# A change to a kernel

A Trainium2 kernel in raw Bass. Each change is traced through the code before it is run; then its result is given, and at the end why.

## The inputs

From the reference program:

~~~python
D_MODEL = 1024
BATCH = 1
SEQ = 512
DEPTH = 1
CHUNK = 64
N_META = 16
Q_BLOCK = 128
HEAD_DIM = 64
N_HEADS_FOX = 8
N_HEADS_SB = 8
WIDTH_FOX = N_HEADS_FOX * HEAD_DIM
WIDTH_SB = N_HEADS_SB * HEAD_DIM
D_FF = 2816
CONV_WIDTH = 3
EPS = 1e-6
SPLIT_SIZES = (WIDTH_FOX, WIDTH_FOX, WIDTH_FOX, N_HEADS_FOX,
               WIDTH_SB, WIDTH_SB, WIDTH_SB, D_MODEL, D_MODEL)
PROJ_WIDTH = sum(SPLIT_SIZES)
SPLIT_POINTS = tuple(sum(SPLIT_SIZES[:i + 1]) for i in range(len(SPLIT_SIZES) - 1))
PLE_DIM = 256
GLA_HEADS = 4
GLA_DK = 128
GLA_DV = 256
GLA_LOWRANK = 16
GLA_TAU = 16.0
GLA_CHUNK = 64
DSA_HEADS = 8
DSA_LATENT = 128
IDX_HEADS = 8
IDX_DIM = 64
TOPK_MAX = 256
REL_BUCKETS = 32
REL_MAX_DIST = 128
IN_SIZES = (
    GLA_HEADS * GLA_DK,
    GLA_HEADS * GLA_DK,
    GLA_HEADS * GLA_DV,
    GLA_HEADS * GLA_DV,
    GLA_LOWRANK,
    DSA_HEADS * DSA_LATENT,
    DSA_LATENT,
    IDX_HEADS * IDX_DIM,
    IDX_DIM,
    IDX_HEADS,
    2 * D_MODEL,
)
def setup_inputs(seed=0):
    out = dict(first_inputs(seed))
    for name, value in second_inputs(seed + 1).items():
        if name != "x":
            out[name + "_2"] = value
    return out
def setup_inputs(seed=0):
    import zlib
    import numpy as np
    out = dict(_drawn_inputs(seed))
    spreads = {}
    factors = {'conv_b': 3.174,
     'ffn1_norm_2': 4.269,
     'mix_norm_2': 2.676,
     'gla_alpha_b_2': 7.122,
     'gla_out_norm_2': 6.235,
     'ckv_norm_2': 8.0,
     'ffn2_norm_2': 5.075,
     'ple_norm_2': 8.0}
    for name, (base, spread) in spreads.items():
        noise = np.random.default_rng([zlib.crc32(name.encode()), seed]).standard_normal(out[name].shape)
        drawn = base * np.exp(spread * noise) if base else spread * noise
        out[name] = __import__('jax').numpy.asarray(drawn.astype(out[name].dtype))
    for name, factor in factors.items():
        out[name] = (out[name] * factor).astype(out[name].dtype)
    return out
~~~

## The kernel

This version passes the check below. Parts that the changes do not touch are left out, as marked.

~~~python
import math
from contextlib import ExitStack
import numpy as np
import concourse.bass as bass
from concourse import mybir
F32 = mybir.dt.float32
F32R = mybir.dt.float32r
I32 = mybir.dt.int32
ALU = mybir.AluOpType
ACT = mybir.ActivationFunctionType
AX = mybir.AxisListType
P = 128
D = 1024
KC = D // P
META = 16
SEQ = 512
T1 = SEQ + META
HALF = T1 // 2
BANK = 512
FF = 2816
FC = FF // P
# ... lines 22 to 29 left out
U_O = U_GATES + 8
U_WOUT = U_O + 4
U_UP = U_WOUT + 4
U_DOWN = U_UP + FC
U_END1 = U_DOWN + FC // 2
U_F1I = U_END1
U_F1O = U_F1I + FC
U_GQK = U_F1O + FC // 2
# ... lines 38 to 45 left out
U_DSAO = U_MG2 + 4
U_MIXO = U_DSAO + 4
U_F2I = U_MIXO + 4
# ... lines 49 to 52 left out
(G_PRE, G_MIX, G_FFN, G_POST, G_F1, G_MIX2, G_GLA, G_F2, G_PLE, G_FIN) = range(0, 80, 8)
# ... lines 54 to 58 left out
C_N = C_BF + 1
# ... lines 60 to 62 left out
    def up(self, ins):
        ins.then_inc(self.sem, 1)
        self.n += 1
        return self.n
    def wait(self, value=None):
        self.eng.wait_ge(self.sem, self.turn + (self.n if value is None else value))
    def enter(self, turns_done, per_turn):
        self.first, self.per = self.n, per_turn
# ... lines 71 to 77 left out
    both = [np.stack(cut[i:i + 2]) for i in range(0, len(cut), 2)]
# ... lines 79 to 135 left out
def build(nc, wstream, h0, fw, cvec, alpha_w, rel_bias, p2, ident_c, masks_c, gmask_c, onehot_c, out):
    n_units = wstream.shape[0]
    with ExitStack() as ctx:
        signals = {}
        def sig(name):
            if name not in signals:
                signals[name] = ctx.enter_context(nc.semaphore(name))
            return signals[name]
        place = {"at": 16512}
        def at(name, shape, dt=F32, offset=None):
            size = int(np.prod(shape[1:])) * 4
            if offset is None:
                offset = place["at"]
                place["at"] += (size + 31) // 32 * 32
            return nc.alloc_sbuf_tensor_at(name, list(shape), dt, offset=offset)
# ... lines 151 to 155 left out
        xhi = at("xhi", [P, KC, T1], F32R)
        xlo = at("xlo", [P, KC, T1], F32R)
        arena = place["at"]
# ... lines 159 to 162 left out
        cv = at("cv", [P, C_N])
# ... lines 164 to 167 left out
        temp = place["at"]
# ... lines 169 to 174 left out
        one_col = small[:, 0:1]
        neg_col = small[:, 1:2]
        eps_col = small[:, 2:3]
        ps = ctx.enter_context(nc.psum_tensor("ps", [P, 8 * BANK], F32))
        regions = ps[:].rearrange("p (r c) -> p r c", c=2 * BANK)
        LO = BANK - HALF
        def chunks1(b, n=2):
            return regions[:, 2 * b:2 * b + n, LO:LO + T1]
        def bank(i, n=1):
            return ps[:, i * BANK:(i + n) * BANK]
# ... lines 185 to 206 left out
        att = temp + 4 * T1 + 64
# ... lines 208 to 212 left out
        nident_r = at("nident_r", [P, P], F32R, offset=att + 16 * T1 + 5632)
        fox_p = [at(f"fox_p{i}", [P, T1], offset=gates_at + 4 * T1 * (11 + i)) for i in range(4)]
        assert 4 * T1 + 64 + 16 * T1 + 6144 <= room, room
# ... lines 216 to 221 stand in the diff
        mix = at("mix", [P, KC, SEQ], offset=x_at)
        x2hi = at("x2hi", [P, KC, SEQ], F32R, offset=x_at)
        x2lo = at("x2lo", [P, KC, SEQ], F32R, offset=x_at + 4 * KC * SEQ)
        sq = [at(f"sq{i}", [P, T1], offset=temp + 4 * T1 * i) for i in range(2)]
        nt = [at(f"nt{i}", [P, T1], offset=temp + 4 * T1 * (2 + i)) for i in range(3)]
        sq_sum = at("sq_sum", [P, T1], offset=temp + 4 * T1 * 8)
        root = [at(f"root{i}", [P, T1], offset=temp + 4 * T1 * (5 + i)) for i in range(3)]
        hhi = at("hhi", [P, FC, SEQ], F32R, offset=arena)
        hlo = at("hlo", [P, FC, SEQ], F32R, offset=arena + 4 * FC * SEQ)
# ... lines 231 to 236 stand in the diff
        outb = [at(f"outb{i}", [P, D], offset=arena + 4 * KC * SEQ + 4096 * i) for i in range(4)]
        assert room >= 19008, room
# ... lines 239 to 278 left out
        myh = at("myh", [P, 8, SEQ], F32R, offset=arena + 49152)
        myl = at("myl", [P, 8, SEQ], F32R, offset=arena + 65536)
        dt_ = [at(f"dt{i}", [P, 2, SEQ], offset=temp + 4096 * i) for i in range(2)]
# ... lines 282 to 300 left out
        SBI = [None]
# ... lines 302 to 337 left out
            return bank(4 + x)[:, 0:P * (FOX[n][1] + 1)]
        def fox_item(n, x):
# ... lines 340 to 345 stand in the diff
            return slice(64 * x, 64 * x + 64)
        def sb_width(n):
            return BANK if SBI[n] is not None else 5 * 64
        def stick_places(n, to):
# ... lines 350 to 356 left out
            every = to[:, c, 0:SEQ].rearrange("p (a b) -> p a b", b=2 * P)[:, :, 0:P]
# ... lines 358 to 368 left out
        def norm_places(n):
            T, at_ = NORMS[n]
            if T == T1:
                scale = regions[:, at_, LO:LO + T1]
                return scale, [slice(0, HALF), slice(HALF, T1)]
            return bank(at_), [slice(0, SEQ)]
# ... lines 375 to 383 stand in the diff
            sp.dma_start(cv[:], cvec).then_inc(sig("gains_in"), 16)
# ... lines 385 to 397 left out
        def _(pool):
# ... lines 399 to 413 left out
            with pool.Fori(1, n_units // 2) as i:
                for b in range(2):
# ... lines 416 to 418 left out
                    low_part(b, 3).then_inc(sig("lo_done"), 1)
# ... lines 420 to 426 stand in the diff
        def _(act):
# ... lines 428 to 434 left out
            def hi_of(u):
                if u < n_units:
                    weights_hi(u % 2, u // 2, u < 2)
            def rsqrt_of(total, share):
# ... lines 439 to 441 left out
                nc.scalar.activation(y, total, ACT.Ln, bias=eps_col, scale=share).then_inc(sig("log_done"), 1)
                act.wait_ge(sig("log_done"), n + 1)
                nc.scalar.activation(y, y, ACT.Exp, scale=-0.5).then_inc(sig("root_done"), 1)
# ... lines 445 to 478 stand in the diff
                rsqrt_of(norm_places(n)[0], 1.0 / D)
# ... lines 480 to 612 left out
            for m in range(8):
# ... lines 614 to 619 left out
                act.wait_ge(sig("y_sum"), m + 1)
# ... lines 621 to 629 stand in the diff
                act.wait_ge(sig("gate_ready"), i + (done + 1))
                if not first:
                    act.wait_ge(sig("prod"), i + done)
                return func(i)
            def conv_gate(i):
                nc.scalar.activation(gact[:], cg[:], ACT.Gelu_apprx_tanh).then_inc(sig("gate_act"), 1)
            def hidden_hi(i, unit0, done):
                b = (unit0 + 1) % 2
# ... lines 638 to 652 stand in the diff
                def silu(i):
                    nc.scalar.activation(gact[:], cg[:], ACT.Silu).then_inc(sig("gate_act"), 1)
                hi_of(unit0 + 2)
                hi_of(unit0 + 3)
                folded_root(n)
                act.wait_ge(sig("gate_ready"), done + 1)
                silu(0)
                act.wait_ge(sig("prod"), done + 1)
                nc.scalar.copy(hhi[:, 0:2, :], cvl[:]).then_inc(sig("hid_hi"), 1)
                with act.Fori(1, FC // 2) as i:
                    hidden_act(i, False, unit0, done, silu)
                    hidden_hi(i, unit0, done)
                for u in range(unit0 + FC, unit0 + FC + FC // 2 - 1):
                    hi_of(u + 2)
            swiglu(U_F1I, 1, 4)
            squares(hview, SEQ, lambda k: act.wait_ge(sig("down_evac"), KC + k + 1), U_GQK + 1)
            act.wait_ge(sig("unit_done"), U_GQK)
            act.dma_start(bucket[:], onehot_c).then_inc(sig("aux_in"), 16)
            act.dma_start(relb[:], rel_bias).then_inc(sig("aux_in"), 16)
# ... lines 672 to 678 stand in the diff
                    act.wait_ge(sig("evac2"), u - U_GQK)
            def side_out(u0, c, dst, src, func, scale=1.0):
# ... lines 681 to 787 left out
            for n in range(ND + 3):
# ... lines 789 to 801 left out
                if 0 <= m < ND:
# ... lines 803 to 816 stand in the diff
            raw_x(G_PLE, "down_evac", lambda k: 2 * KC + k + 1)
            hi_of(U_PLEG + 1)
# ... lines 819 to 828 left out
            nc.scalar.preload_act_table_set("natural_log_exp_and_others")
# ... lines 830 to 836 stand in the diff
                                     ).then_inc(sig("fin_ready"), 1)
            act.wait_ge(sig("total_done"), 9)
# ... lines 839 to 845 left out
        def _(dve):
# ... lines 847 to 849 left out
            def add_square(n, k):
# ... lines 851 to 857 stand in the diff
                n = roots[0]
# ... lines 859 to 873 left out
                step.wait()
                return y
            def norm():
# ... lines 877 to 896 stand in the diff
                return vec.tensor_tensor(dst, pair(src), scale, ALU.mult)
            def make_x(view, gain, T, base, xh=xhi, xl=xlo):
                scale = norm()
                for k in range(KC + 1):
                    if k < KC:
                        if k >= 3:
                            dve.wait_ge(sig("x_ready"), base + k - 2)
                        vec.scalar_tensor_tensor(out=nt[k % 3][:, 0:T], in0=view(k),
                                                 scalar=cv[:, gain + k:gain + k + 1], in1=scale,
                                                 op0=ALU.mult, op1=ALU.mult).then_inc(sig("nt_ready"), 1)
                    if k >= 1:
                        dve.wait_ge(sig("xhi_ready"), base + k)
                        vec.tensor_tensor(xl[:, k - 1, 0:T], nt[(k - 1) % 3][:, 0:T],
                                          xh[:, k - 1, 0:T].bitcast(F32), ALU.subtract
                                          ).then_inc(sig("x_ready"), 1)
            def add_normed(gain, T, first_token, base, mix, low=None):
                scale = norm()
                for k in range(KC + 1):
# ... lines 915 to 920 left out
                    if k >= 1:
                        step.wait(step.n - (1 if k < KC else 0))
                        hk = h[:, k - 1, first_token:first_token + T]
                        vec.tensor_tensor(hk, hk, nt[(k - 1) % 3][:, 0:T], ALU.add
                                          ).then_inc(sig("res_ready"), 1)
                    if low is not None and k >= 2:
# ... lines 927 to 933 stand in the diff
            dve.wait_ge(sig("gains_in"), 16)
            for k in range(KC):
                dve.wait_ge(sig("xhi_ready"), k + 1)
# ... lines 937 to 1086 left out
            for n in range(SB_STEPS):
# ... lines 1088 to 1100 left out
                if n < NS:
                    for x in range(2):
                        dve.wait_ge(sig("sb_l"), sb_item(n, x))
                        if n >= 1:
                            dve.wait_ge(sig("sb_acc"), sb_item(n - 1, x))
# ... lines 1106 to 1111 stand in the diff
            for m in range(8):
                if m % 2 == 0:
# ... lines 1114 to 1123 left out
                dve.wait_ge(sig("y_evac"), m + 1)
                vec.tensor_tensor(t0[:], t0[:], t1[:], ALU.add).then_inc(sig("y_sum"), 1)
# ... lines 1126 to 1146 stand in the diff
                            ins = vec.tensor_scalar(dst[:, c, :], src, wcol, bcol, ALU.mult, ALU.add)
                        else:
                            step.wait(step.n - 1)
                            ins = vec.scalar_tensor_tensor(out=dst[:, c, :], in0=src, scalar=wcol,
                                                           in1=dst[:, c, :], op0=ALU.mult, op1=ALU.add)
                        if tap == 2 and c == 1:
                            ins.then_inc(sig(done), 1)
                        else:
# ... lines 1155 to 1168 stand in the diff
                vec.tensor_tensor(cvl[:], cvl[:], gact[:], ALU.mult).then_inc(sig("prod"), 1)
                dve.wait_ge(sig("prod"), i + 1)
# ... lines 1171 to 1178 left out
            for m in range(KC):
                if m < KC - 1:
# ... lines 1181 to 1193 stand in the diff
                    gate, value = (2, 3) if first else (unit0 % 2, 1 - unit0 % 2)
                    dve.wait_ge(sig("unit_done"), i * 2 + (unit0 + 1))
# ... lines 1196 to 1203 left out
                    vec.tensor_tensor(cvl[:], cvl[:], gact[:], ALU.mult).then_inc(sig("prod"), 1)
# ... lines 1205 to 1367 left out
                vec.tensor_tensor(gc, gc, pair(bank(2 * (u % 2), 2)), ALU.mult).then_inc(sig("evac2"), 1)
# ... lines 1369 to 1437 left out
                vec.tensor_tensor(tc_[:], tc_[:], g1[:, 2 * c:2 * c + 2, :], ALU.add).then_inc(sig("my_ready"), 1)
# ... lines 1439 to 1441 left out
            for c in range(4):
                u = U_MIXO + c
                hc = h[:, 2 * c:2 * c + 2, META:T1]
                dve.wait_ge(sig("unit_done"), u + 1)
                vec.tensor_tensor(hc, hc, pair(bank(2 * (u % 2), 2)), ALU.add).then_inc(sig("evac2"), 1)
# ... lines 1447 to 1455 stand in the diff
                by_fold(sgp[:, 2 * i:2 * i + 2, :], bank(2 * (u % 2), 2)).then_inc(sig("pg_ready"), 1)
# ... lines 1457 to 1474 left out
        def _(pe):
            mm = nc.tensor.matmul
            norms = [1]
            def tile_products(slot, tile, places, xh, xl, first, last):
                cols = slice(tile * P, (tile + 1) * P)
                for p_, (w, xx) in enumerate(((whi, xh), (whi, xl), (wlo, xh))):
                    for dst, tok in places:
                        ins = mm(dst, w[slot][:, cols], xx(tok), start=first and p_ == 0, stop=last and p_ == 2,
                                 skip_group_check=True)
                return ins
            def places_of(b, c, T):
                if T == T1:
                    r = regions[:, 2 * b + c, :]
                    return [(r[:, LO:BANK], slice(0, HALF)), (r[:, BANK:BANK + HALF], slice(HALF, T1))]
                return [(bank(2 * b + c), slice(0, SEQ))]
            def unit(b, T, xh, xl, x_base=None, chunks=2, x_sig="x_ready", to=None):
                order = [(c, k) for c in range(chunks) for k in range(KC)]
                if x_base is not None:
                    order = [(c, k) for k in range(KC) for c in range(2)]
                for c, k in order:
                    if x_base is not None and c == 0:
                        pe.wait_ge(sig(x_sig), x_base + k + 1)
                    ins = tile_products(b, 2 * k + c, places_of(b if to is None else to, c, T),
                                        lambda tok: xh[:, k, tok], lambda tok: xl[:, k, tok],
                                        k == 0, k == KC - 1)
                ins.then_inc(sig("unit_done"), 1)
            def norm():
                n = norms[0]
# ... lines 1503 to 1521 stand in the diff
            def chunk_tile(u, c, k, banks):
                return tile_products(u % 2, 2 * k + c, wide_places(banks), lambda tok: xhi[:, k, tok],
                                     lambda tok: xlo[:, k, tok], k == 0, k == KC - 1)
            def v_tile(u0, j, k, banks):
                w = (u0 + k // 4) % 2
                cols, tok = slice((k % 4) * BANK, (k % 4 + 1) * BANK), v_tokens(j)
# ... lines 1528 to 1680 left out
            for n in range(SB_STEPS):
                if n < NS:
# ... lines 1683 to 1698 left out
                    else:
# ... lines 1700 to 1708 left out
                        for x in range(2):
                            for q, (head, i, _) in enumerate(SBI[n]):
                                col = 0 if q == 0 else BANK - P * (i + 1)
# ... lines 1712 to 1715 left out
                if m >= 0:
                    w, subs = sb_width(m), SBI[m] if SBI[m] is not None else [(0, 4, 0)]
                    tw = P if SBI[m] is not None else 64
                    for x in range(2):
                        pe.wait_ge(sig("sb_sp"), sb_item(m, x))
                        acc_, sp_ = bank(4 + 2 * (m % 2) + x), sb_p[x]
# ... lines 1722 to 1727 stand in the diff
                                         neg_col.to_broadcast([P, P]), later.to_broadcast([P, b, tw]), start=False,
                                         stop=False, skip_group_check=True)
# ... lines 1730 to 1766 left out
            for j in range(4):
                u = U_WOUT + j
                pe.wait_ge(sig("lo_done"), u + 1)
                if j >= 2:
                    pe.wait_ge(sig("mix_ready"), j - 1)
                else:
# ... lines 1773 to 1797 stand in the diff
                        pe.wait_ge(sig("lo_done"), unit0 + q + 1)
                    if k not in seen:
# ... lines 1800 to 1822 stand in the diff
                                                lambda tok: hid_row(hhi, row, tok), lambda tok: hid_row(hlo, row, tok),
                                                first and kk == 0, last and kk == 1)
# ... lines 1825 to 1836 left out
                for q in range(rest):
# ... lines 1838 to 1841 left out
                    two((unit0 + j) % 2, j, False, j == FC // 2 - 1).then_inc(sig("unit_done"), 1)
            def hid_row(t, row, tok):
# ... lines 1844 to 1852 stand in the diff
            pe.wait_ge(sig("down_evac"), KC)
            def swiglu(unit0, layer, order):
                done, b = layer * (FC // 2), unit0 % 2
                def units_of_pair(i, after):
                    pe.wait_ge(sig("lo_done"), i * 2 + (unit0 + 1))
                    if after:
                        pe.wait_ge(sig("gate_ready"), i + done)
                    unit(b, SEQ, x2hi, x2lo)
                    pe.wait_ge(sig("lo_done"), i * 2 + (unit0 + 2))
# ... lines 1862 to 1876 stand in the diff
                def one(b, i, wait_out, base=None):
                    pe.wait_ge(sig("lo_done"), i + (u0 + 1))
# ... lines 1879 to 2078 left out
            for k in range(KC):
                pe.wait_ge(sig("fin_ready"), k + 1)
                for j in range(2):
                    ins = turn(j, k)
# ... lines 2083 to 2089 stand in the diff
            ins.then_inc(sig("total_done"), 1)
            for j in (2, 3):
# ... lines 2092 to 2097 left out
def shape_constants():
    r, c = np.arange(P)[:, None], np.arange(P)[None, :]
    q = np.arange(META)[None, :]
    late = r - (P - META)
# ... lines 2102 to 2113 left out
    return np.eye(P, dtype=np.float32), masks.astype(np.float32), packed, onehot
# ... lines 2115 to 2126 left out
        args.append(nc.dram_tensor(name, a.shape, _mybir.dt.from_np(a.dtype), kind="ExternalInput").ap())
    for i, (shape, dtype) in enumerate(_OUTS):
# ... lines 2129 to 2133 left out
~~~

## The check

Each version is built for the chip and then run in the instruction-level simulator with its race detector on. The run must end, and the outputs must be finite and agree with the reference within bounds. A version can fail by a data race, a semaphore race, a deadlock, NaN or inf, wrong values, a read of memory that it has not written, or a refusal by the build. The simulator fills memory that was never written with NaN and refuses most reads of bytes that still belong to an earlier tile.

## Change 1, to the kernel above

~~~diff
--- before.py
+++ after.py
@@ -216,6 +216,7 @@
         sb_l = [at(f"sb_l{i}", [P, BANK], offset=att + 2048 * i) for i in range(2)]
         sb_p = [at(f"sb_p{i}", [P, BANK], offset=att + 4096 + 2048 * i) for i in range(2)]
         sb_a = [at(f"sb_a{i}", [P, BANK], offset=att + 16 * T1 + 2048 * i) for i in range(2)]
+        sb_s = [at(f"sb_s{i}", [P, 2 * P], offset=att + 16 * T1 + 6144 + 1024 * i) for i in range(2)]
         yhi, ylo = xhi, xlo
         mix1 = at("mix1", [P, KC, T1], offset=arena)
         yt = [at(f"yt{i}", [P, T1], offset=temp + 4 * T1 * i) for i in range(4)]
@@ -231,6 +232,10 @@
         cg = at("cg", [P, 2, SEQ], offset=temp)
         gact = at("gact", [P, 2, SEQ], offset=temp + 4096)
         cvl = at("cvl", [P, 2, SEQ], offset=temp + 8192)
+        up = at("up", [P, 2, T1], offset=temp + 12288)
+        fold1 = at("fold1", [P, T1], offset=temp + 16512)
+        first_up = at("first_up", [P, 4, T1], offset=arena + 4 * FC * SEQ + 24576)
+        sqa1 = at("sqa1", [P, KC, T1], offset=arena + 4 * FC * SEQ + 4096)
         fold = at("fold", [P, SEQ], offset=temp + 12672)
         sqa = at("sqa", [P, KC, SEQ], offset=arena + 24576)
         fin = at("fin", [P, KC, SEQ], offset=arena)
@@ -340,6 +345,10 @@
             return 2 * n + x if n else 1
         def sb_item(n, x):
             return 2 * n + x + 1
+        def has_sums(n):
+            return SBI[n] is not None and SBI[n][-1][1] >= 2
+        def sums_by(n, x):
+            return 2 * sum(1 for e in range(n) if has_sums(e)) + x + 1
         def o_bank(n):
             return bank(2 + n % 2)
         def rows_of(x):
@@ -375,9 +384,12 @@
         up0, f1, g2_, f2 = U_UP % 2, U_F1I % 2, U_GQK % 2, U_F2I % 2
         NORMS = [(T1, 2), (T1, 2 * up0), (T1, 2 * (1 - up0)), (SEQ, 2 * (1 - f1)), (SEQ, 2 * (1 - f1) + 1),
                  (SEQ, 2 * (1 - g2_)), (SEQ, 2 * (1 - f2) + 1), (SEQ, 6)]
-        BY_PE = [2]
-        BY_ADDING = [1, 3, 4, 5, 6, 7, 8]
-        FOLDED = [4, 6, 7]
+        LAST_BY_PE = [1, 3]
+        FOLDED = [2, 4, 6, 7]
+        def adds_before(n):
+            return sum(6 if e in LAST_BY_PE else 7 for e in range(1, n))
+        def hview(k):
+            return h[:, k, META:T1]
         block = ctx.enter_context(nc.Block())
         @block.sync
         def _(sp):
@@ -420,7 +432,7 @@
             for k in range(1, KC):
                 pool.wait_ge(sig("sq_done"), 8 * 8 + k + 1)
                 if k >= 2:
-                    pool.wait_ge(sig("sq_added"), 7 * BY_ADDING.index(8) + k - 1)
+                    pool.wait_ge(sig("sq_added"), adds_before(8) + k - 1)
                 nc.gpsimd.tensor_tensor(sq_sum[:, 0:SEQ], sq_sum[:, 0:SEQ], sq[k % 2][:, 0:SEQ], ALU.add
                                         ).then_inc(sig("sq_added"), 1)
         @block.scalar
@@ -445,34 +457,30 @@
             def squares(view, T, wait_source, late=None):
                 n = norms[0]
                 norms[0] += 1
-                if n != 2:
-                    nc.scalar.preload_act_table_set("natural_log_exp_and_others")
+                nc.scalar.preload_act_table_set("natural_log_exp_and_others")
                 for k in range(KC):
                     wait_source(k)
-                    dst = sq[k % 2]
-                    if n in BY_PE:
-                        if k >= 2:
-                            act.wait_ge(sig("sq_used"), 7 * BY_PE.index(n) + k - 1)
-                    elif k == 0:
-                        dst = sq_sum
-                    elif k >= 3:
-                        act.wait_ge(sig("sq_added"), 7 * BY_ADDING.index(n) + k - 2)
+                    dst = sq[k % 2] if k else sq_sum
+                    if k >= 3:
+                        act.wait_ge(sig("sq_added"), adds_before(n) + k - 2)
                     nc.scalar.activation(dst[:, 0:T], view(k), ACT.Square).then_inc(sig("sq_done"), 1)
-                if late is not None:
+                if late is not None and n not in LAST_BY_PE:
                     hi_of(late)
                 act.wait_ge(sig("total_done"), n + 1)
                 total, _ = norm_places(n)
                 rsqrt_of(total, 1.0 / D)
+                if late is not None and n in LAST_BY_PE:
+                    hi_of(late)
             def split_x(turn, x, T):
                 for k in range(KC):
                     act.wait_ge(sig("nt_ready"), turn * KC + k + 1)
                     nc.scalar.copy(x[:, k, 0:T], nt[k % 3][:, 0:T]).then_inc(sig("xhi_ready"), 1)
-            def raw_x(gain, source, before):
-                for k in range(KC):
+            def raw_x(gain, source, before, chunks=range(KC), view=hview, xh=x2hi, squared=sqa):
+                for k in chunks:
                     act.wait_ge(sig(source), before(k))
-                    nc.scalar.activation(x2hi[:, k, :], hview(k), ACT.Copy, scale=cv[:, gain + k:gain + k + 1]
-                                         ).then_inc(sig("xhi_ready"), 1)
-                    nc.scalar.activation(sqa[:, k, :], hview(k), ACT.Square).then_inc(sig("sq_done"), 1)
+                    nc.scalar.activation(xh[:, k, 0:view(k).shape[-1]], view(k), ACT.Copy,
+                                         scale=cv[:, gain + k:gain + k + 1]).then_inc(sig("xhi_ready"), 1)
+                    nc.scalar.activation(squared[:, k, :], view(k), ACT.Square).then_inc(sig("sq_done"), 1)
             def folded_root(n):
                 norms[0] += 1
                 act.wait_ge(sig("total_done"), n + 1)
@@ -621,9 +629,13 @@
                 nc.scalar.copy(yhi[:, m, :], yt[2 * (m % 2)][:]).then_inc(sig("y_hi"), 1)
             for u in range(U_WOUT, U_UP - 1):
                 hi_of(u + 2)
-            squares(lambda k: mix1[:, k, :], T1, lambda k: act.wait_ge(sig("mix_ready"), k // 2 + 1), U_UP + 1)
-            squares(lambda k: h[:, k, :], T1, lambda k: act.wait_ge(sig("res_ready"), k + 1))
-            split_x(0, xhi, T1)
+            def mixed(k):
+                if k < 7:
+                    act.wait_ge(sig("mix_ready"), k // 2 + 1)
+                else:
+                    act.wait_ge(sig("unit_done"), U_WOUT + 4)
+            squares(lambda k: mix1[:, k, :] if k < 7 else regions[:, 3, LO:LO + T1], T1, mixed, U_UP + 1)
+            raw_x(G_FFN, "res_ready", lambda k: k + 1, view=lambda k: h[:, k, :], xh=xhi, squared=sqa1)
             def hidden_act(i, first, unit0, done, func):
                 b = unit0 % 2
                 weights_hi(b, i + ((unit0 - b) // 2 + 1))
@@ -638,15 +650,24 @@
                 weights_hi(b, i + ((unit0 + 1 - b) // 2 + 1))
                 act.wait_ge(sig("prod"), i + (done + 1))
                 nc.scalar.copy(hhi[:, bass.ds(i * 2, 2), :], cvl[:]).then_inc(sig("hid_hi"), 1)
-            hidden_act(0, True, U_UP, 0, conv_gate)
-            hidden_hi(0, U_UP, 0)
+            hi_of(U_UP + 2)
+            hi_of(U_UP + 3)
+            folded_root(2)
+            act.wait_ge(sig("gate_ready"), 1)
+            conv_gate(0)
+            act.wait_ge(sig("prod"), 1)
+            nc.scalar.copy(hhi[:, 0:2, :], cvl[:]).then_inc(sig("hid_hi"), 1)
             with act.Fori(1, FC // 2) as i:
                 hidden_act(i, False, U_UP, 0, conv_gate)
                 hidden_hi(i, U_UP, 0)
             for u in range(U_DOWN, U_END1 - 1):
                 hi_of(u + 2)
-            squares(lambda k: mix[:, k, :], SEQ, lambda k: act.wait_ge(sig("down_evac"), k + 1), U_END1 + 1)
-            hview = lambda k: h[:, k, META:T1]
+            def put_down(k):
+                if k < 7:
+                    act.wait_ge(sig("down_evac"), k + 1)
+                else:
+                    act.wait_ge(sig("unit_done"), U_END1)
+            squares(lambda k: mix[:, k, :] if k < 7 else bank(7), SEQ, put_down, U_END1 + 1)
             raw_x(G_F1, "res_ready", lambda k: KC + k + 1)
             def swiglu(unit0, layer, n):
                 done = layer * (FC // 2)
@@ -672,7 +693,7 @@
             act.dma_start(aw[:], alpha_w).then_inc(sig("aux_in"), 16)
             act.dma_start(ga_m[:].bitcast(mybir.dt.int32), gmask_c[:, 0:P]).then_inc(sig("aux_in"), 16)
             act.dma_start(gb_m[:].bitcast(mybir.dt.int32), gmask_c[:, P:7 * P // 4]).then_inc(sig("aux_in"), 16)
-            split_x(1, x2hi, SEQ)
+            split_x(0, x2hi, SEQ)
             def in_order(u):
                 act.wait_ge(sig("unit_done"), u + 1)
                 if u > U_GQK:
@@ -803,14 +824,17 @@
                     j, hd = DI[m]
                     act.wait_ge(sig("da_o"), m + 1)
                     nc.scalar.copy(x2hi[:, hd, j * P:(j + 1) * P], bank(6 + m % 2)[:, 0:P]).then_inc(sig("da_hi"), 1)
-            for u in range(U_DSAO, U_F2I - 1):
+            for u in range(U_DSAO, U_MIXO):
                 hi_of(u + 2)
-                if u < U_MIXO:
-                    i = u - U_DSAO
-                    act.wait_ge(sig("my_ready"), i + 1)
-                    nc.scalar.copy(myh[:, 2 * i:2 * i + 2, :], dt_[i % 2][:]).then_inc(sig("my_hi"), 1)
+                i = u - U_DSAO
+                act.wait_ge(sig("my_ready"), i + 1)
+                nc.scalar.copy(myh[:, 2 * i:2 * i + 2, :], dt_[i % 2][:]).then_inc(sig("my_hi"), 1)
             nc.scalar.preload_act_table_set("natural_log_exp_and_others")
-            raw_x(G_F2, "evac2", lambda k: U_MIXO - U_GQK + k // 2 + 1)
+            for u in range(U_MIXO, U_F2I):
+                c = u - U_MIXO
+                if c < 3:
+                    hi_of(u + 2)
+                raw_x(G_F2, "evac2", lambda k: U_MIXO - U_GQK + k // 2 + 1, chunks=(2 * c, 2 * c + 1))
             hi_of(U_F2I + 1)
             swiglu(U_F2I, 2, 6)
             nc.scalar.preload_act_table_set("natural_log_exp_and_others")
@@ -830,7 +854,7 @@
             for k in range(KC):
                 act.wait_ge(sig("ple_added"), k + 1)
                 if k >= 3:
-                    act.wait_ge(sig("sq_added"), 7 * BY_ADDING.index(8) + k - 2)
+                    act.wait_ge(sig("sq_added"), adds_before(8) + k - 2)
                 nc.scalar.activation(sq[k % 2][:, 0:SEQ] if k else sq_sum[:, 0:SEQ], hview(k), ACT.Square
                                      ).then_inc(sig("sq_done"), 1)
                 nc.scalar.activation(fin[:, k, :], hview(k), ACT.Copy, scale=cv[:, G_FIN + k:G_FIN + k + 1]
@@ -851,7 +875,7 @@
                 T, _ = NORMS[n]
                 dve.wait_ge(sig("sq_done"), 8 * n + k + 1)
                 if k >= 2:
-                    dve.wait_ge(sig("sq_added"), 7 * BY_ADDING.index(n) + k - 1)
+                    dve.wait_ge(sig("sq_added"), adds_before(n) + k - 1)
                 vec.tensor_tensor(sq_sum[:, 0:T], sq_sum[:, 0:T], sq[k % 2][:, 0:T], ALU.add
                                   ).then_inc(sig("sq_added"), 1)
             def refined(total, share, done=None):
@@ -877,20 +901,23 @@
                 total, _ = norm_places(norms[0])
                 norms[0] += 1
                 return refined(total, 1.0 / D)
-            def raw_low(gain, k, base):
+            def raw_low(gain, k, base, view=hview, xh=x2hi, xl=x2lo):
+                T = view(k).shape[-1]
                 dve.wait_ge(sig("xhi_ready"), base + k + 1)
-                vec.scalar_tensor_tensor(out=x2lo[:, k, :], in0=hview(k), scalar=cv[:, gain + k:gain + k + 1],
-                                         in1=x2hi[:, k, :].bitcast(F32), op0=ALU.mult, op1=ALU.subtract
+                vec.scalar_tensor_tensor(out=xl[:, k, 0:T], in0=view(k), scalar=cv[:, gain + k:gain + k + 1],
+                                         in1=xh[:, k, 0:T].bitcast(F32), op0=ALU.mult, op1=ALU.subtract
                                          ).then_inc(sig("x_ready"), 1)
-            def folded_norm(n):
-                done = 7 * BY_ADDING.index(n)
+            def folded_sums(n, squared=sqa):
+                done = adds_before(n)
                 for k in range(1, KC):
                     dve.wait_ge(sig("sq_done"), 8 * n + k + 1)
                     if k >= 2:
                         dve.wait_ge(sig("sq_added"), done + k - 1)
-                    vec.tensor_tensor(sqa[:, 0, :], sqa[:, 0, :], sqa[:, k, :], ALU.add).then_inc(sig("sq_added"), 1)
+                    vec.tensor_tensor(squared[:, 0, :], squared[:, 0, :], squared[:, k, :], ALU.add
+                                      ).then_inc(sig("sq_added"), 1)
+            def folded_norm(n, to):
                 y = norm()
-                vec.tensor_copy(fold[:], y).then_inc(sig("fold_ready"), 1)
+                vec.tensor_copy(to[:], y).then_inc(sig("fold_ready"), 1)
                 dve.wait_ge(sig("fold_ready"), FOLDED.index(n) + 1)
             def by_fold(dst, src):
                 scale = fold[:].rearrange("p (a n) -> p a n", a=1).to_broadcast([P, 2, SEQ])
@@ -927,7 +954,6 @@
                         low(k - 2)
                 if low is not None:
                     low(KC - 1)
-            hview = lambda k: h[:, k, META:T1]
             step.up(vec.memset(small[:, 0:1], 1.0))
             step.up(vec.memset(small[:, 1:2], -1.0))
             vec.memset(small[:, 2:3], EPS).then_inc(sig("cols_ready"), 1)
@@ -1106,6 +1132,18 @@
                         vec.scalar_tensor_tensor(out=sb_p[x][:, 0:w], in0=bank(4 + 2 * (n % 2) + x)[:, 0:w], scalar=0.0,
                                                  in1=sb_l[x][:, 0:w], op0=ALU.max, op1=ALU.add
                                                  ).then_inc(sig("sb_sp"), 1)
+                    for x in range(2):
+                        if not has_sums(n):
+                            continue
+                        i, sp_, sum_ = SBI[n][-1][1], sb_p[x][:, BANK - P * (SBI[n][-1][1] + 1):], sb_s[x]
+                        dve.wait_ge(sig("sb_sp"), sb_item(n, x))
+                        ins = vec.tensor_tensor(sum_[:, (i - 2) * P:(i - 1) * P], sp_[:, (i - 1) * P:i * P],
+                                                sp_[:, i * P:(i + 1) * P], ALU.add)
+                        if i == 3:
+                            step.up(ins)
+                            step.wait()
+                            ins = vec.tensor_tensor(sum_[:, 0:P], sp_[:, P:2 * P], sum_[:, P:2 * P], ALU.add)
+                        ins.then_inc(sig("sb_sum"), 1)
             for d in outs_of(FOX_STEPS + SB_STEPS - 1):
                 dense_out(d)
             stick_lo(NS - 1)
@@ -1126,21 +1164,34 @@
                 dve.wait_ge(sig("y_hi"), m + 1)
                 vec.tensor_tensor(ylo[:, m, :], t0[:], yhi[:, m, :].bitcast(F32), ALU.subtract
                                   ).then_inc(sig("y_lo"), 1)
-            for j in range(4):
+            for j in range(3):
                 u = U_WOUT + j
                 dve.wait_ge(sig("unit_done"), u + 1)
                 vec.tensor_copy(mix1[:, 2 * j:2 * j + 2, :], chunks1(u % 2)).then_inc(sig("mix_ready"), 1)
-                for k in range(1, KC):
-                    if j == (2 if k < 6 else 3):
-                        add_square(1, k)
-            dve.wait_ge(sig("mix_ready"), 4)
-            add_normed(G_MIX, T1, 0, 0, mix1)
-            dve.wait_ge(sig("res_ready"), KC)
-            make_x(lambda k: h[:, k, :], G_FFN, T1, 8)
-            def conv(dst, b, i, col, done):
+            for k in range(1, 6):
+                add_square(1, k)
+            dve.wait_ge(sig("mix_half"), 1)
+            vec.tensor_copy(mix1[:, 6, :], regions[:, 2, LO:LO + T1]).then_inc(sig("mix_ready"), 1)
+            add_square(1, 6)
+            dve.wait_ge(sig("sq_done"), 16)
+            vec.tensor_copy(mix1[:, 7, :], regions[:, 3, LO:LO + T1]).then_inc(sig("mix_ready"), 1)
+            dve.wait_ge(sig("mix_ready"), 5)
+            whole = lambda k: h[:, k, :]
+            add_normed(G_MIX, T1, 0, 0, mix1, lambda k: raw_low(G_FFN, k, KC, whole, xhi, xlo))
+            folded_sums(2, sqa1)
+            for q in range(2):
+                dve.wait_ge(sig("unit_done"), U_UP + q + 1)
+                vec.tensor_copy(first_up[:, 2 * q:2 * q + 2, :], chunks1(q)).then_inc(sig("raw_out"), 1)
+            folded_norm(2, fold1)
+            every = fold1[:].rearrange("p (a n) -> p a n", a=1)
+            dve.wait_ge(sig("raw_out"), 2)
+            vec.tensor_tensor(first_up[:], first_up[:], every.to_broadcast([P, 4, T1]), ALU.mult
+                              ).then_inc(sig("raw_scaled"), 1)
+            dve.wait_ge(sig("raw_scaled"), 1)
+            def conv(dst, up, i, col, done):
                 for tap in range(3):
                     for c in range(2):
-                        src = regions[:, 2 * b + c, LO + META - 2 + tap:LO + META - 2 + tap + SEQ]
+                        src = up[:, c, META - 2 + tap:META - 2 + tap + SEQ]
                         wcol = cv[:, bass.ds(i * 2 + (C_CW + 2 * FC * tap + col + c), 1)]
                         if tap == 0:
                             bcol = cv[:, bass.ds(i * 2 + (C_CB + col + c), 1)]
@@ -1155,14 +1206,23 @@
                             step.up(ins)
             def hidden_conv(i, first):
                 b = U_UP % 2
-                dve.wait_ge(sig("unit_done"), i * 2 + (U_UP + 1))
+                used = slice(META - 2, T1)
+                scale = every[:, :, used].to_broadcast([P, 2, SEQ + 2])
                 if not first:
+                    dve.wait_ge(sig("unit_done"), i * 2 + (U_UP + 1))
+                    vec.tensor_tensor(up[:, :, used], chunks1(b)[:, :, used], scale, ALU.mult
+                                      ).then_inc(sig("up_gate"), 1)
+                    dve.wait_ge(sig("up_gate"), i)
                     dve.wait_ge(sig("gate_act"), i)
-                conv(cg, b, i, 0, "gate_ready")
-                dve.wait_ge(sig("unit_done"), i * 2 + (U_UP + 2))
+                conv(cg, first_up[:, 0:2] if first else up, i, 0, "gate_ready")
                 if not first:
+                    dve.wait_ge(sig("gate_ready"), i + 1)
+                    dve.wait_ge(sig("unit_done"), i * 2 + (U_UP + 2))
+                    vec.tensor_tensor(up[:, :, used], chunks1(1 - b)[:, :, used], scale, ALU.mult
+                                      ).then_inc(sig("up_value"), 1)
+                    dve.wait_ge(sig("up_value"), i)
                     dve.wait_ge(sig("hid_lo"), i)
-                conv(cvl, 1 - b, i, FC, "val_ready")
+                conv(cvl, first_up[:, 2:4] if first else up, i, FC, "val_ready")
                 dve.wait_ge(sig("val_ready"), i + 1)
                 step.wait()
                 dve.wait_ge(sig("gate_act"), i + 1)
@@ -1181,13 +1241,16 @@
                     dve.wait_ge(sig("down_done"), m + 1)
                 else:
                     dve.wait_ge(sig("unit_done"), U_END1)
+                if m == KC - 1:
+                    add_square(3, 6)
+                    dve.wait_ge(sig("sq_done"), 8 * 3 + KC)
                 vec.tensor_copy(mix[:, m, :], bank(m)).then_inc(sig("down_evac"), 1)
-                if m >= 2:
+                if 2 <= m < KC - 1:
                     add_square(3, m - 1)
-            add_square(3, KC - 1)
             dve.wait_ge(sig("down_evac"), KC)
             add_normed(G_POST, SEQ, META, KC, mix, lambda k: raw_low(G_F1, k, 2 * KC))
-            folded_norm(4)
+            folded_sums(4)
+            folded_norm(4, fold)
             def swiglu(unit0, layer):
                 done = layer * (FC // 2)
                 def one(i, first):
@@ -1447,9 +1510,11 @@
                 dve.wait_ge(sig("evac2"), u - U_GQK + 1)
                 for k in (2 * c, 2 * c + 1):
                     raw_low(G_F2, k, 4 * KC)
-            folded_norm(6)
+            folded_sums(6)
+            folded_norm(6, fold)
             swiglu(U_F2I, 2)
-            folded_norm(7)
+            folded_sums(7)
+            folded_norm(7, fold)
             for i in range(4):
                 u = U_PLEG + i
                 dve.wait_ge(sig("unit_done"), u + 1)
@@ -1503,19 +1568,17 @@
                 norms[0] += 1
                 T, _ = NORMS[n]
                 total, parts = norm_places(n)
-                if n in BY_ADDING:
-                    pe.wait_ge(sig("sq_added"), 7 * (BY_ADDING.index(n) + 1))
-                    src = sqa[:, 0, :] if n in FOLDED else sq_sum
+                pe.wait_ge(sig("sq_added"), adds_before(n + 1))
+                src = sq_sum if n not in FOLDED else sqa1[:, 0, :] if n == 2 else sqa[:, 0, :]
+                for tok in parts:
+                    ins = mm(total[:, tok], one_col.to_broadcast([P, P]), src[:, tok], start=True,
+                             stop=n not in LAST_BY_PE, skip_group_check=True)
+                if n in LAST_BY_PE:
+                    pe.wait_ge(sig("sq_done"), 8 * n + KC)
                     for tok in parts:
-                        ins = mm(total[:, tok], one_col.to_broadcast([P, P]), src[:, tok], start=True, stop=True)
-                    ins.then_inc(sig("total_done"), 1)
-                    return
-                for k in range(KC):
-                    pe.wait_ge(sig("sq_done"), 8 * n + k + 1)
-                    for tok in parts:
-                        ins = mm(total[:, tok], one_col.to_broadcast([P, P]), sq[k % 2][:, tok],
-                                 start=(k == 0), stop=(k == KC - 1))
-                    ins.then_inc(sig("sq_used" if k < KC - 1 else "total_done"), 1)
+                        ins = mm(total[:, tok], one_col.to_broadcast([P, P]), sq[1][:, tok], start=False, stop=True,
+                                 skip_group_check=True)
+                ins.then_inc(sig("total_done"), 1)
             def wide_places(banks):
                 r = regions[:, banks[0] // 2, :]
                 return [(r[:, LO:BANK], slice(0, HALF)), (r[:, BANK:BANK + HALF], slice(HALF, T1))]
@@ -1722,6 +1785,14 @@
                         ins = mm(acc_[:, 0:w], ntri, sp_[:, 0:w], start=False, stop=False, skip_group_check=True)
                         for q, (head, i, _) in enumerate(subs):
                             col = 0 if q == 0 else BANK - P * (i + 1)
+                            if has_sums(m) and i >= 2:
+                                pe.wait_ge(sig("sb_sum"), sums_by(m, x))
+                                mm(acc_[:, col:col + (i - 1) * P], neg_col.to_broadcast([P, P]), sb_s[x][:, 0:(i - 1) * P],
+                                   start=False, stop=False, skip_group_check=True)
+                                ins = mm(acc_[:, col + (i - 1) * P:col + i * P], neg_col.to_broadcast([P, P]),
+                                         sp_[:, col + i * P:col + (i + 1) * P], start=False, stop=False,
+                                         skip_group_check=True)
+                                continue
                             for b in range(1, i + 1):
                                 later = sp_[:, col + b * tw:col + (b + 1) * tw].rearrange("p (a c) -> p a c", a=1)
                                 ins = mm(acc_[:, col:col + b * tw].rearrange("p (b c) -> p b c", c=tw),
@@ -1773,25 +1844,24 @@
                     pe.wait_ge(sig("y_evac"), 7 + j)
                 if j == 0:
                     unit(u % 2, T1, yhi, ylo, 0, x_sig="y_lo")
+                elif j < 3:
+                    unit(u % 2, T1, yhi, ylo)
                 else:
-                    unit(u % 2, T1, yhi, ylo)
+                    for c in range(2):
+                        for k in range(KC):
+                            ins = tile_products(u % 2, 2 * k + c, places_of(u % 2, c, T1), lambda tok: yhi[:, k, tok],
+                                                lambda tok: ylo[:, k, tok], k == 0, k == KC - 1)
+                        ins.then_inc(sig("unit_done" if c else "mix_half"), 1)
             pe.wait_ge(sig("mix_ready"), 3)
             norm()
-            pe.wait_ge(sig("mix_ready"), 4)
-            norm()
-            def up_pair(i, unit0, T, done, first=False, x_base=None):
-                b = unit0 % 2
-                pe.wait_ge(sig("lo_done"), i * 2 + (unit0 + 1))
-                if not first:
-                    pe.wait_ge(sig("gate_ready"), i + done)
-                unit(b, T, xhi, xlo, x_base)
-                pe.wait_ge(sig("lo_done"), i * 2 + (unit0 + 2))
-                if not first:
-                    pe.wait_ge(sig("val_ready"), i + done)
-                else:
-                    pe.wait_ge(sig("x_ready"), x_base + KC)
-                unit(1 - b, T, xhi, xlo)
-            def raw_pair(unit0, x_base, order):
+            pe.wait_ge(sig("mix_ready"), 5)
+            def up_unit(i, q, waits):
+                b = q
+                pe.wait_ge(sig("lo_done"), i * 2 + (U_UP + q + 1))
+                if waits:
+                    pe.wait_ge(sig("up_value" if q else "up_gate"), i - 1)
+                unit(b, T1, xhi, xlo)
+            def raw_pair(unit0, x_base, order, T, xh, xl, to):
                 b, seen = unit0 % 2, set()
                 for q, k in order:
                     if ("unit", q) not in seen:
@@ -1800,23 +1870,22 @@
                         pe.wait_ge(sig("x_ready"), x_base + k + 1)
                     seen |= {("unit", q), k}
                     for c in range(2):
-                        ins = tile_products((b + q) % 2, 2 * k + c, places_of(2 + q, c, SEQ), lambda tok: x2hi[:, k, tok],
-                                            lambda tok: x2lo[:, k, tok], k == 0, k == KC - 1)
+                        ins = tile_products((b + q) % 2, 2 * k + c, places_of(to + q, c, T), lambda tok: xh[:, k, tok],
+                                            lambda tok: xl[:, k, tok], k == 0, k == KC - 1)
                     if k == KC - 1:
                         ins.then_inc(sig("unit_done"), 1)
             def down(unit0, layer):
                 pairs, up_b = (layer + 1) * (FC // 2), (unit0 - FC) % 2
                 if layer == 0:
-                    free = [(range(4 * up_b, 4 * up_b + 4), "gate_ready"),
-                            (range(4 - 4 * up_b, 8 - 4 * up_b), "val_ready")]
+                    free = [(range(0, 4), "up_gate", pairs - 1), (range(4, 8), "up_value", pairs - 1)]
                 else:
-                    free = [(range(4, 8), "hid_hi"), (range(2 * up_b, 2 * up_b + 2), "gate_ready"),
-                            (range(2 - 2 * up_b, 4 - 2 * up_b), "val_ready")]
-                all_free = [(range(KC), None)]
+                    free = [(range(4, 8), "hid_hi", pairs - 1), (range(2 * up_b, 2 * up_b + 2), "gate_ready", pairs),
+                            (range(2 - 2 * up_b, 4 - 2 * up_b), "val_ready", pairs)]
+                all_free = [(range(KC), None, 0)]
                 def two(b, j, first, last):
-                    for m, freed in [(m, f) for banks, f in (free if first else all_free) for m in banks]:
+                    for m, freed, count in [(m, f, e) for banks, f, e in (free if first else all_free) for m in banks]:
                         if freed is not None:
-                            pe.wait_ge(sig(freed), pairs - (1 if freed == "hid_hi" else 0))
+                            pe.wait_ge(sig(freed), count)
                         for kk in range(2):
                             row = j * 2 + kk
                             ins = tile_products(b, kk * KC + m, [(bank(m), slice(0, SEQ))],
@@ -1844,9 +1913,23 @@
                 if isinstance(row, int):
                     return t[:, row, tok]
                 return t[:, bass.ds(row, 1), tok].rearrange("p a n -> p (a n)")
-            up_pair(0, U_UP, T1, 0, True, 8)
-            with pe.Fori(1, FC // 2) as i:
-                up_pair(i, U_UP, T1, 0)
+            both = [(q, k) for k in range(4) for q in range(2)] + [(q, k) for q in range(2) for k in range(4, KC)]
+            raw_pair(U_UP, KC, both, T1, xhi, xlo, 0)
+            pe.wait_ge(sig("lo_done"), U_UP + 3)
+            pe.wait_ge(sig("raw_out"), 1)
+            for c in range(2):
+                if c == 1:
+                    pe.wait_ge(sig("raw_out"), 2)
+                    norm()
+                for k in range(KC):
+                    ins = tile_products(0, 2 * k + c, places_of(0, c, T1), lambda tok: xhi[:, k, tok],
+                                        lambda tok: xlo[:, k, tok], k == 0, k == KC - 1)
+            ins.then_inc(sig("unit_done"), 1)
+            pe.wait_ge(sig("fold_ready"), 1)
+            up_unit(1, 1, False)
+            with pe.Fori(2, FC // 2) as i:
+                for q in range(2):
+                    up_unit(i, q, True)
             down(U_DOWN, 0)
             pe.wait_ge(sig("down_evac"), 4)
             norm()
@@ -1862,15 +1945,15 @@
                     if after:
                         pe.wait_ge(sig("val_ready"), i + done)
                     else:
-                        pe.wait_ge(sig("fold_ready"), layer)
+                        pe.wait_ge(sig("fold_ready"), layer + 1)
                     unit(1 - b, SEQ, x2hi, x2lo)
-                raw_pair(unit0, 2 * KC * layer, order)
+                raw_pair(unit0, 2 * KC * layer, order, SEQ, x2hi, x2lo, 2)
                 norm()
                 units_of_pair(1, False)
                 with pe.Fori(2, FC // 2) as i:
                     units_of_pair(i, True)
                 down(unit0 + FC, layer)
-            swiglu(U_F1I, 1, [(q, k) for k in range(4) for q in range(2)] + [(q, k) for q in range(2) for k in range(4, KC)])
+            swiglu(U_F1I, 1, both)
             pe.wait_ge(sig("down_evac"), KC + 4)
             norm()
             def units(u0, n, xh, xl, x_base=None, x_sig="x_ready"):
@@ -2083,7 +2166,7 @@
                     if k == KC - 1:
                         ins.then_inc(sig("out_turned"), 1)
             pe.wait_ge(sig("ple_added"), KC)
-            pe.wait_ge(sig("sq_added"), 7 * len(BY_ADDING))
+            pe.wait_ge(sig("sq_added"), adds_before(9))
             for j in range(4):
                 ins = mm(bank(4)[:, j:j + 1], sq_sum[:, j * P:(j + 1) * P], one_col, start=(j == 0), stop=(j == 3),
                          skip_group_check=True)
~~~

### Trace

1. Hunks in order.
- SBUF: `sb_s` (2 of 1024 B), `up`, `fold1`, `first_up`, `sqa1`.
- `has_sums`, `sums_by`; `LAST_BY_PE=[1,3]`, `FOLDED=[2,4,6,7]`, `adds_before`; Pool count.
- ACT: `squares`, `raw_x`, norms 1 and 3 with k=7 read from PSUM, norm 2 folded, `split_x(0,..)`, MIXO loop regrouped.
- DVE: `raw_low`, `folded_sums`/`folded_norm`, block sums `sb_sum`, WOUT evacuation with `mix_half`, `raw_out`, `raw_scaled`, `up_gate`, `up_value`, down evacuation.
- PE: norm, block-sum matmuls, split last WOUT unit, `raw_pair`, `up_unit`, down's `free`, `fold_ready` counts.

2. Space in temp. T1=528, a row is 2112 B. `att`=temp+2176. `nident_r` ends at att+8448+6144=temp+16768, so `sb_s` covers temp+16768..18816. `up` covers 12288..16512, `fold1` 16512..18624. `assert room >= 19008` covers all three, though the older assert was not raised.

3. Space in arena. `hlo` starts at 45056. `sqa1` is 49152..66048 and `first_up` 69632..78080, both inside `hlo` (ends 90112). hlo rows 0,1 end at 49152, just below `sqa1`; rows 2,3 come at i=1, after `total_done` 3. `first_up` overlaps rows 12 on, written at i=6, and is read only at i=0. `mix1` ends at 16896. No clash.

4. Does `fold1` (16512) overlap its source y? root[2] is 14784..16896, which would overlap; root[0] is 10560..12672. The choice of y is in left-out lines. The printed `fold` at 12672 equals root[1], and roots by `n%3` would make norm 4 copy onto itself; this suggests root[0] but does not prove it. No fault can be founded here. `cvl` and `up` overwrite the roots only after the `fold_ready` wait. `fold1` overlaps `sq_sum` (16896): norm 1's PE read is over before norm 2, and norm 3 writes `sq_sum` after down_evac, once all conv pairs are consumed.

5. Block sums. Before, block j of acc received the sum of sp_b for b>j. For i=3: `sum_[P:2P]`=s2+s3, `sum_[0:P]`=s1+s2+s3, and the second matmul puts s3 on block 2. For i=2: block 0 gets s1+s2, block 1 gets s2. Equal. The same-engine read for i=3 has `step.up`/`step.wait()`. The read of `sb_p` follows the `sb_sp` wait. `sums_by`: the first step with sums gives 1 and 2, the next 3 and 4, matching increments x=0 then x=1. Can DVE rewrite `sb_s` while PE reads it? DVE waits `sb_acc` for item n-1 before step n, and the new matmuls sit in the group it closes; the increment line itself is left out. Columns: DVE takes BANK-P*(i+1), PE takes 0 for q=0; these agree for a lone i=3, and for i=2 as second entry. The packing list is not printed.

6. Norm 1 counts. ACT k=7 waits `sq_added` ≥ 5, so sq[1] of k=5 is consumed. DVE adds k=1..5, copies chunk 6 after `mix_half`, then adds k=6: six adds, `adds_before(2)`=6. `mix_ready` reaches 3, 4, 5; ACT's k=6 asks 4. ACT reads region 3 (banks 6,7) after `unit_done`; DVE copies the same banks only after `sq_done` 16. The DVE copy of region 2 uses banks 4,5 while PE fills 6,7. These fixed region numbers need U_UP even; its defining lines are left out, but U_WOUT..U_UP is four units and the pattern is used consistently.

7. PE norm 1: region 0, after `mix_ready` 3, so unit j=2 has been evacuated. start=True from `sq_sum`, then start=False from sq[1] after `sq_done` 16. Each half lies in its own bank, so the first matmul's clearing of has_written bits cannot disturb the other half. Correct sum of squares.

8. x for UP. ACT writes xhi (=yhi) after `res_ready`, which follows `total_done` 2, after every WOUT matmul on PE; matmuls complete in program order by the Trainium skill's page "TensorE: Matmul & The Clock Gate". `raw_low` waits `xhi_ready` 8+k+1, while PE waits `x_ready` 8+k+1. Region 0's total was read by ACT and DVE before any x_ready beyond 8.

9. Could norm 2 deadlock? PE runs units 0,1; ACT `hi_of(U_UP+2)`, `hi_of(U_UP+3)` need those units done only. PE waits lo_done U_UP+3, raw_out 1, chunk 0; raw_out 2 then frees region 2 for the total; `sq_added` must be 13 = 6+7. ACT's root, then DVE `fold_ready` 1, which PE awaits before overwriting region 2. DVE's `raw_out` copies precede its norm wait. No cycle.

10. Conv loop. i=1: DVE waits unit_done U_UP+3, writes `up`, up_gate=1, waits 1, gate conv; waits gate_ready 2 before refilling `up` with the value half, up_value=1. PE i=2 waits up_gate 1, up_value 1; i=10 waits 9. Down waits 10 of each, from i=1..10. Slice 14..528 is 514 wide, and tap 2 ends at 528. Each product has one PSUM input, the other in SBUF, within the Trainium skill's page "PSUM — Partial Sum Buffer" rule. The bias is applied after scaling, as before.

11. Norm 3. Evacuations m=2..6 add 1..5, m=7 adds 6 then waits sq_done 32. Count 6+7+6=19=`adds_before(4)`. ACT reads bank 7 after unit_done U_END1; DVE reads it after ACT. Later users wait down_evac KC.

12. Remaining counts. `fold_ready`: norms 2,4,6,7 give 1..4; swiglu layers 1,2 ask 2,3. `split_x(0)` fits, since one `make_x` went away. `adds_before(8)`=47, (9)=54, used by Pool, ACT and PE alike. ACT's norm counter: 1, folded 2, 3, 4.

13. MIXO regrouping: `hi_of` reaches U_F2I at c=2, as before. `x2hi` writes now come earlier, each behind evac2, hence after DSAO. `sqa` 24576..40960 does not meet `myh` at 49152.

14. No printed line gives a failure. The riskiest new access is DVE's copy of banks 6,7 beside ACT's square of them, closed by `dve.wait_ge(sig("sq_done"), 16)`. What remains open is unseen: the root buffer choice and the SBI packing. The forecast is a pass.

Verdict before the run: it passes the check (chance of passing: 80 in 100).

### Result

The version passed the check. It also gave the right result on a Trainium2 chip.

## Why change 1 passed

A near version read memory that it had not written, or went out of bounds:

~~~text
RuntimeError: Attempt to read data for sbuf tensor sq0_117 (id: 74) accessed memory that's potentially conflicting with
  - dt0_197 (line 150, 
~~~

From that version to this one:

~~~diff
--- before.py
+++ after.py
@@ -1579,12 +1579,5 @@
                         ins = mm(total[:, tok], one_col.to_broadcast([P, P]), sq[1][:, tok], start=False, stop=True,
                                  skip_group_check=True)
-                    ins.then_inc(sig("total_done"), 1)
-                    return
-                for k in range(KC):
-                    pe.wait_ge(sig("sq_done"), 8 * n + k + 1)
-                    for tok in parts:
-                        ins = mm(total[:, tok], one_col.to_broadcast([P, P]), sq[k % 2][:, tok],
-                                 start=(k == 0), stop=(k == KC - 1))
-                    ins.then_inc(sig("sq_used" if k < KC - 1 else "total_done"), 1)
+                ins.then_inc(sig("total_done"), 1)
             def wide_places(banks):
                 r = regions[:, banks[0] // 2, :]
~~~

The delicate place is the PE `norm()`. Its new tail is one `ins.then_inc(sig("total_done"), 1)` for every norm, with no loop over `sq` behind it. `src = sq_sum if n not in FOLDED else sqa1[:, 0, :] if n == 2 else sqa[:, 0, :]` picks the buffer that holds the summed squares, and only `LAST_BY_PE = [1, 3]` adds a second product, from `sq[1]` after `sq_done` reaches 8n+8.

In the near version the increment and `return` stood inside the `LAST_BY_PE` branch, so norms 2, 4, 5, 6 and 7 went on into the old loop over `sq[k % 2]`. A folded norm never writes `sq`: `raw_x` puts its squares in `squared`. Its increments of `sq_done` still satisfy the loop's waits, so nothing stops the read. `sq[0]` and `dt_[0]` both start at `temp`, and the message names `sq0` against `dt0`. The reader is likely norm 6, the first folded norm after `dt_` is used. At norms 2 and 4 `sq[0]` probably still held the squares of norms 1 and 3, so the loop would give a wrong total silently (not run separately).

The deciding rule, no reads of bytes held by another tile, is the checker's, shown by the message.

The trace in hindsight. The forecast was right. Step 7 came closest to the deciding place, but it followed only norm 1; the folded norms' path through `norm()`, with a single product and a single increment, was never traced, and step 12 checked only their counts. Recounted: `adds_before` gives 6, 13, 19, 47 and 54 for 2, 3, 4, 8 and 9, and `fold_ready` reaches 1 to 4. Step 4 rested on left-out lines for the buffer of y, and part of step 5 on the unprinted packing list and `sb_acc` increment. The passing check and the right chip result leave no failure from either doubt, though they do not show which root buffer is used.

To carry over. When a reduction moves from a per-chunk loop to pre-added buffers, follow each norm index through every branch of the consumer and confirm that the buffer it reads was written for that norm; a satisfied semaphore does not show that this buffer was the one filled.
